# A change to a kernel

A Trainium2 kernel in raw Bass. Each change is traced through the code before it is run; then its result is given, and at the end why.

## The inputs

From the reference program:

~~~python
D_MODEL = 1024
BATCH = 1
SEQ = 512
DEPTH = 2
GRID_W = 64
CTX_LEN = 256
N_MIXERS = 4
KIND_POOL = 0
KIND_CONV = 1
KIND_MLA = 2
KIND_DIFF = 3
ATTN_KINDS = (KIND_MLA, KIND_DIFF)
Q_BLOCK = 128
ROPE_BASE = 10000.0
NORM_EPS = 1e-6
D_FF = 4 * D_MODEL
POOL_WINDOWS = (2, 4, 8, 16)
POOL_GROUP = D_MODEL // len(POOL_WINDOWS)
CONV_WIDTH = 3
MLA_HEADS = D_MODEL // 128
MLA_NOPE = 128
MLA_ROPE = 64
MLA_V = 128
MLA_Q_LORA = 3 * D_MODEL // 8
MLA_KV_LORA = D_MODEL // 4
MLA_SCALE = (MLA_NOPE + MLA_ROPE) ** -0.5
DIFF_HEADS = D_MODEL // 128
DIFF_HEAD_DIM = D_MODEL // (2 * DIFF_HEADS)
DIFF_SCALE = DIFF_HEAD_DIM ** -0.5
kernel_name = "hybrid_interleaved_diffusion_trunk"
_drawn_inputs = setup_inputs
def setup_inputs(seed: int = 0) -> dict:
    key = jax.random.key(seed)
    k = jax.random.split(key, 24)
    def nrm(i, shape, scale):
        return jax.random.normal(k[i], shape, jnp.float32) * scale
    n_pool = len(range(KIND_POOL, DEPTH, N_MIXERS))
    n_conv = len(range(KIND_CONV, DEPTH, N_MIXERS))
    n_mla = len(range(KIND_MLA, DEPTH, N_MIXERS))
    n_diff = len(range(KIND_DIFF, DEPTH, N_MIXERS))
    D = D_MODEL
    return dict(
        x=nrm(0, (BATCH, SEQ, D), 1.0),
        c=nrm(1, (BATCH, D), 1.0),
        ctx=nrm(2, (BATCH, CTX_LEN, D), 1.0),
        c_ctx=nrm(3, (D,), 1.0),
        ada_w=nrm(4, (DEPTH, D, 6 * D), 0.5 * D ** -0.5),
        ada_b=nrm(5, (DEPTH, 6 * D), 0.02),
        norm_g=1.0 + nrm(6, (DEPTH, 4, D), 0.05),
        ffn_w1=nrm(7, (DEPTH, D, D_FF), D ** -0.5),
        ffn_w2=nrm(8, (DEPTH, D_FF, D), D_FF ** -0.5),
        pool_w=nrm(9, (n_pool, len(POOL_WINDOWS), POOL_GROUP, POOL_GROUP), POOL_GROUP ** -0.5),
        pool_scale=1.0 + nrm(10, (n_pool, D), 0.1),
        conv_in_w=nrm(11, (n_conv, D, 3 * D), D ** -0.5),
        conv_w=nrm(12, (n_conv, CONV_WIDTH, D), CONV_WIDTH ** -0.5),
        conv_out_w=nrm(13, (n_conv, D, D), D ** -0.5),
        mla_w_down=nrm(14, (n_mla, D, MLA_Q_LORA + MLA_KV_LORA + MLA_ROPE), D ** -0.5),
        mla_g_q=1.0 + nrm(15, (n_mla, MLA_Q_LORA), 0.05),
        mla_g_kv=1.0 + nrm(16, (n_mla, MLA_KV_LORA), 0.05),
        mla_w_uq=nrm(17, (n_mla, MLA_Q_LORA, MLA_HEADS * (MLA_NOPE + MLA_ROPE)), MLA_Q_LORA ** -0.5),
        mla_w_ukv=nrm(18, (n_mla, MLA_KV_LORA, MLA_HEADS * (MLA_NOPE + MLA_V)), MLA_KV_LORA ** -0.5),
        mla_w_o=nrm(19, (n_mla, MLA_HEADS * MLA_V, D), (MLA_HEADS * MLA_V) ** -0.5),
        diff_w_qkv=nrm(20, (n_diff, D, 3 * D), D ** -0.5),
        diff_lambda=nrm(21, (n_diff, 4, DIFF_HEAD_DIM), 0.1),
        diff_g_subln=1.0 + nrm(22, (n_diff, 2 * DIFF_HEAD_DIM), 0.05),
        diff_w_o=nrm(23, (n_diff, D, D), D ** -0.5),
    )
def setup_inputs(seed=0):
    import zlib
    import numpy as np
    out = dict(_drawn_inputs(seed))
    spreads = {}
    factors = {}
    for name, (base, spread) in spreads.items():
        noise = np.random.default_rng([zlib.crc32(name.encode()), seed]).standard_normal(out[name].shape)
        drawn = base * np.exp(spread * noise) if base else spread * noise
        out[name] = __import__('jax').numpy.asarray(drawn.astype(out[name].dtype))
    for name, factor in factors.items():
        out[name] = (out[name] * factor).astype(out[name].dtype)
    return out
~~~

## The kernel

This version passes the check below. Parts that the changes do not touch are left out, as marked.

~~~python
from contextlib import ExitStack
import concourse.bass as bass
from concourse import mybir
F32 = mybir.dt.float32
F32R = mybir.dt.float32r
ALU = mybir.AluOpType
ACT = mybir.ActivationFunctionType
P = 128
D = 1024
NC = D // P
T = 512
NT = T // P
FF = 4096
EPS = 1e-6
WINDOWS = (2, 4, 8, 16)
GROUP = D // len(WINDOWS)
UK, UN = 4, 512
BANKS = UN // P
QUARTERS = 4
QF = FF // QUARTERS
Q_UNITS = 8
POOL_U = 0
FFN_U = (1, 1 + 4 * Q_UNITS + 16)
CONV_U = 1 + 4 * Q_UNITS
OUT_U = CONV_U + 12
UNITS = FFN_U[1] + 4 * Q_UNITS
RAW_SLOTS = 2
CV_GROUPS = (0, 1, 3, 4)
CV_COLS = (0, 256, 128, 384)
SHIFT_M, SCALE_M, GATE_M, SHIFT_F, SCALE_F, GATE_F = range(6)
FIRST_SEGS = (SCALE_M, SHIFT_M, GATE_M, SCALE_F, SHIFT_F)
LATER_SEGS = 7
ADA_SLOTS = 3
ADA_FIRST = len(FIRST_SEGS) * NC
ADA_DVE = 3 * NC
ADA_Q = 2 * LATER_SEGS
LOOP_Q = QUARTERS - 1
LAST_STEPS = (3, 3, 3, 3, 2, 0, 0, 0)
Y_SLOTS = 2
FIRST_SLOTS = (0, 1, 2, 5, 6) + tuple(a % 5 if a < 4 * NC else a % 3 for a in range(5, ADA_FIRST))
V_ADA_B = 0
V_NORM_G = 2 * 6 * NC
V_POOL = V_NORM_G + 2 * 4 * NC
V_CONV = V_POOL + NC
V_C = V_CONV + 3 * NC
V_END = V_C + NC
R_BANK, R2_BANK, Y_BANK, XV_BANK = 6, 5, (0, 7, 7, 7), (1, 4, 4)
ADA_STEPS = (0, 0, 0, 4, 6, 8, 10, 12, 16)
ROW_BANKS = (6, 3)
def trunk(nc, x, c, ada_w, ada_b, norm_g, ffn_w1, ffn_w2, pool_w, pool_scale, conv_in_w, conv_w, conv_out_w, out):
    with ExitStack() as ctx:
        def sb(name, shape, dt=F32):
            return ctx.enter_context(nc.sbuf_tensor(name, shape, dt))
        def sem(name):
            return ctx.enter_context(nc.semaphore(name))
        xs = sb("xs", [P, NC, T])
        in_hi = sb("in_hi", [P, NC, T], F32R)
        in_lo = sb("in_lo", [P, NC, T], F32R)
        mid_hi = sb("mid_hi", [P, NC, T], F32R)
        mid_lo = sb("mid_lo", [P, NC, T], F32R)
# ... lines 61 to 81 left out
        ps = ctx.enter_context(nc.psum_tensor("ps", [P, 8, T], F32))
# ... lines 83 to 87 left out
        xn_tok = ada_sum[:, 3:7, :]
        h_pool = work[:, :, 2, :]
        x_squares = work[:, :, 2, :]
        bands = sums[:, :, :].rearrange("p a t -> p (a t)").rearrange("p (g t) -> p g t", g=len(WINDOWS))
        ends = [work[:, e, 1, :].rearrange("p (g t) -> p g t", g=len(WINDOWS)) for e in range(2)]
        ada_row = ada_sum[0:1, 3:5, :]
        def ada_slot(a):
            s = FIRST_SLOTS[a]
            if s >= 5:
                return y[:, 2 * s - 6:2 * s - 4, :].rearrange("p a t -> p (a t)")
            return ada_raw[:, s, :] if s < ADA_SLOTS else raw[:, 1, (s - ADA_SLOTS) * D:(s - ADA_SLOTS + 1) * D]
        def ada_value(a):
            return 16 * FIRST_SLOTS[:a + 1].count(FIRST_SLOTS[a])
        flat = ada_sum[:, :, :].rearrange("p s d -> p (s d)")
        cgate = flat[:, 0:2 * T].rearrange("p (s t) -> p s t", s=2)
        cu = flat[:, 2 * T:2 * T + 2 * (T + 2)].rearrange("p (s t) -> p s t", s=2)
        vec_in, out_done = sem("vec_in"), sem("out_done")
        x_in = [sem(f"x_in{j}") for j in range(NT)]
        raw_in = [sem(f"raw_in{s}") for s in range(RAW_SLOTS)]
        ada_in = [sem(f"ada_in{s}") for s in range(max(FIRST_SLOTS) + 1)]
        consts_ready, ident_zero, eps_ready = sem("consts_ready"), sem("ident_zero"), sem("eps_ready")
        vec_turned, vec_ready = sem("vec_turned"), sem("vec_ready")
        exp_ready, silu_step = sem("exp_ready"), sem("silu_step")
        x_turned, x_copied = sem("x_turned"), sem("x_copied")
        w_hi_ready, w_lo_ready, w_lo_by_pool = sem("w_hi_ready"), sem("w_lo_ready"), sem("w_lo_by_pool")
# ... lines 113 to 115 left out
        xn_ready, xn_turned, windowed, window_copied = sem("xn_ready"), sem("xn_turned"), sem("windowed"), sem("window_copied")
        ada_rows, row_copied = sem("ada_rows"), sem("row_copied")
# ... lines 118 to 124 left out
        rms_ready, rcp_ready, diag_ready, bcast_done = sem("rms_ready"), sem("rcp_ready"), sem("diag_ready"), sem("bcast_done")
        y_norm, x_new = sem("y_norm"), sem("x_new")
        h_norm, h_full, h_hi, h_lo = sem("h_norm"), sem("h_full"), sem("h_hi"), sem("h_lo")
# ... lines 128 to 132 left out
        def pair(u):
            return (u - 1) // 2
        def unit_wait(eng, first, pairs):
            if first:
                eng.wait_ge(unit_done, pairs + 1)
            else:
                eng.wait_ge(bank_done, NC + BANKS * (pairs + 1))
        def raw_value(u):
            n = 0
            for v in range(u % 2, u + 1, 2):
                n += 32 if CONV_U <= v < OUT_U and (v - CONV_U) // 2 in CV_GROUPS else 16
            return n
        def col(base, chunk):
            return vec[:, base + chunk:base + chunk + 1]
        GATES = ((0, 2), (0, 5), (1, 2), (1, 5))
        INPUTS = ((0, 3), (1, 0), (1, 3))
        VECTORS = ((0, 0, SCALE_M, 0), (1, 0, SHIFT_M, 1),
# ... lines 150 to 154 left out
        AT_BOUNDARY = ((3, 4, None), (6, 7, 8), (9, 10, 11), (None, None, None))
        GATE_MADE = (3, 6, 9, 12)
        INPUT_MADE = (5, 8, 11)
        SECOND = (None, CONV_U + 1, FFN_U[1] + 1)
        def add_wait(eng, sem_x, value):
            if isinstance(value, int) and value <= 0:
                return
            eng.wait_ge(sem_x, value)
        def split_wait(eng, u, q=0):
            eng.wait_ge(w_lo_ready, q * Q_UNITS + (u + 1))
        def ada_landed(i, last):
            n = [FIRST_SLOTS.count(s) for s in range(ADA_SLOTS)]
            if last:
                return 16 * (n[i % 3] + (LOOP_Q * LATER_SEGS if i % 3 < 2 else 0) + i // 3 + 1)
            return 16 * (n[i % 2] + i // 2 + 1)
        def last_units(j):
            at = sum(LAST_STEPS[:j])
            return range(at, at + LAST_STEPS[j])
        def raw_cols(slot, cols=slice(0, UN)):
            return raw[:, slot, :].rearrange("p (k n) -> p k n", k=UK)[:, :, cols]
        def w_rows(w):
            return w.rearrange("(k p) n -> p k n", p=P)
        @block.sync
        def _(sp):
            sp.dma_start(vec_rows[0:V_NORM_G, 0, :], ada_b.rearrange("l (r p) -> (l r) p", p=P)).then_inc(vec_in, 16)
            at = 0
            for v, n in ((norm_g.rearrange("l g (r p) -> (l g r) p", p=P), V_POOL - V_NORM_G),
                         (pool_scale.rearrange("l (r p) -> (l r) p", p=P), NC),
                         (conv_w.rearrange("l w (r p) -> (l w r) p", p=P), 3 * NC),
                         (c.rearrange("l (r p) -> (l r) p", p=P), NC)):
                sp.dma_start(vec_rows[at:at + n, 1, :], v).then_inc(vec_in, 16)
                at += n
            for j in range(NT):
                sp.dma_start(x_tok[:, j, :], x[0, j * P:(j + 1) * P, :]).then_inc(x_in[j], 16)
            def load_ada(a):
                if FIRST_SLOTS[a] in FIRST_SLOTS[:a]:
                    before = max(b for b in range(a) if FIRST_SLOTS[b] == FIRST_SLOTS[a])
                    if before >= ADA_DVE:
                        sp.wait_ge(ada_rows, before - ADA_DVE + 1)
                    else:
                        sp.wait_ge(ada_used, before + 1)
                seg, k = FIRST_SEGS[a // NC], a % NC
                sp.dma_start(ada_slot(a), ada_w[0, k * P:(k + 1) * P, seg * D:(seg + 1) * D]).then_inc(ada_in[FIRST_SLOTS[a]], 16)
            def load_mlp(layer, q, j):
                u = FFN_U[layer] + j
                if u > 1 or not isinstance(q, int):
                    sp.wait_ge(w_lo_ready, q * Q_UNITS + (u - 1))
                if j < 4:
                    src = ffn_w1[layer, (j % 2) * UK * P:(j % 2 + 1) * UK * P,
                                 bass.ds(q * QF + (j // 2) * UN, UN)]
                else:
                    src = ffn_w2[layer, bass.ds(q * QF + (j % 2) * UK * P, UK * P),
                                 (j // 2 - 2) * UN:(j // 2 - 1) * UN]
                sp.dma_start(raw_cols(u % 2), w_rows(src)).then_inc(raw_in[u % 2], 16)
            for a in range(ADA_SLOTS + Y_SLOTS):
                load_ada(a)
            sp.wait_ge(x_turned, NC)
            sp.wait_ge(x_sq, NT)
            sp.wait_ge(xn_ready, NT)
            for a in range(ADA_SLOTS + Y_SLOTS, 2 * NC):
                load_ada(a)
            sp.dma_start(raw[:, 0, :].rearrange("p (g n) -> p g n", g=2 * len(WINDOWS)),
                         pool_w[0].rearrange("g (k p) n -> p (g k) n", p=P)).then_inc(raw_in[0], 16)
            for a in range(2 * NC, 4 * NC + 3):
                load_ada(a)
            sp.wait_ge(ada_rows, NC)
            load_mlp(0, 0, 0)
            for a in range(4 * NC + 3, ADA_FIRST):
                load_ada(a)
            with sp.Fori(0, LOOP_Q) as q:
                for j in range(1, Q_UNITS):
                    load_mlp(0, q, j)
                load_mlp(0, q + 1, 0)
            for j in range(1, Q_UNITS):
                load_mlp(0, LOOP_Q, j)
            for u in range(CONV_U, FFN_U[1]):
                split_wait(sp, u - 2)
                if u < OUT_U:
                    g, kk = (u - CONV_U) // 2, (u - CONV_U) % 2
                    rows = conv_in_w[0, kk * UK * P:(kk + 1) * UK * P, :]
# ... lines 235 to 239 left out
                    else:
                        n = (g // 3) * UN
                        sp.dma_start(raw_cols(u % 2), w_rows(rows[:, n:n + UN])).then_inc(raw_in[u % 2], 16)
                else:
                    g, kk = (u - OUT_U) // 2, (u - OUT_U) % 2
# ... lines 245 to 249 left out
            for half in range(2):
                for j in range(NT):
                    if half == 1 and j >= 2:
                        sp.wait_ge(out_by_dve, j - 1)
                    else:
                        sp.wait_ge(out_by_act, half * NT + j + 1)
                    sp.dma_start(out[0, j * P:(j + 1) * P, half * T:(half + 1) * T],
                                 x_tok[:, j, half * T:(half + 1) * T]).then_inc(out_done, 16)
            sp.wait_ge(out_done, 16 * 2 * NT)
        @block.tensor
        def _(pe):
# ... lines 261 to 265 left out
                def products(kk, m):
                    n = kk * UN + cols[m]
                    a, b = w_hi[:, u % 2, n:n + P], w_lo[:, u % 2, n:n + P]
                    o = ps[:, banks[m], :]
                    nc.tensor.matmul(o, a, hi[:, chunks[kk], :], start=first and kk == 0, stop=False)
                    nc.tensor.matmul(o, a, lo[:, chunks[kk], :], start=False, stop=False)
                    return nc.tensor.matmul(o, b, hi[:, chunks[kk], :], start=False, stop=not first and kk == UK - 1)
# ... lines 273 to 287 left out
            def mlp_unit(layer, q, j):
                u = FFN_U[layer] + j
                half = UK * (j % 2)
                chunks = [half + kk for kk in range(UK)]
                if j < 4:
                    multiply(u, q, in_hi, in_lo, chunks,
                             lambda kk, n=NC * (1 + 2 * layer) + half: pe.wait_ge(h_lo, n + kk + 1), rows_first=j == 1)
                else:
                    multiply(u, q, mid_hi, mid_lo, chunks,
                             lambda kk, n=layer * QUARTERS * NC + half: pe.wait_ge(hid_lo, q * NC + (n + kk + 1)))
            def stat_cols(bank, at, src):
                for j in range(NT):
                    mm = nc.tensor.matmul(ps[:, bank, at + j:at + j + 1], src[:, j * P:(j + 1) * P], ones[:, 0:1],
                                          start=True, stop=True)
                return mm
            def broadcast(k):
                pe.wait_ge(diag_ready, k)
                nc.tensor.matmul(ps[:, R_BANK if k % 2 else R2_BANK, :], ones[:, :], diag_y if k % 2 else diag_x,
                                 start=True, stop=True).then_inc(bcast_done, 1)
            def reduce_vector(i):
                if i is None:
                    return
                s, _, _, bank = VECTORS[i]
                if s is None:
                    pe.wait_ge(row_copied, 2 * (i - 3) + 2)
                    for m in range(NC):
                        mm = nc.tensor.matmul(ps[:, bank, m:m + 1], ada_row[:, i - 3, m * P:(m + 1) * P], ones[0:1, 0:1],
                                              start=True, stop=True)
                    mm.then_inc(ada_cols, 1)
                    return
                pe.wait_ge(ada_used, NC * (i + 1) if i < 3 else ADA_DVE + QUARTERS * ADA_Q)
                for m in range(NC):
                    mm = nc.tensor.matmul(ps[:, bank, m:m + 1], ada_sum[:, s, m * P:(m + 1) * P], ones[:, 0:1],
                                          start=True, stop=True)
                mm.then_inc(ada_cols, 1)
            def ada_unit(a):
                i, k = a // NC - 3, a % NC
                pe.wait_ge(ada_in[FIRST_SLOTS[a]], ada_value(a))
                for half in range(2):
                    mm = nc.tensor.matmul(ps[0:1, ROW_BANKS[i] + half, :], silu_t[:, 3, k:k + 1],
                                          ada_slot(a)[:, half * T:(half + 1) * T], start=k == 0, stop=k == NC - 1)
                mm.then_inc(ada_rows, 1)
            def boundary(b):
                first, second, third = AT_BOUNDARY[b]
                if b > 0 and first is not None:
                    pe.wait_ge(y_sq, NC * b + 4)
                    pe.wait_ge(v_ready, NC * b + 4)
                    reduce_vector(first)
                pe.wait_ge(v_ready, NC * (b + 1))
                pe.wait_ge(yy_added, (NC - 1) * (b + 1))
                stat_cols(Y_BANK[b], 0, sums[:, 0, :]).then_inc(yy_cols, 1)
                if b > 0:
                    reduce_vector(second)
                if b == 3:
                    broadcast(7)
                    for n in range(NC):
                        pe.wait_ge(x_new, NC * 3 + n + 1)
                        if n == 4:
                            pe.wait_ge(out_by_act, NT)
                        for j in range(NT):
                            tr = nc.tensor.transpose(ps[:, j, (n % 4) * P:(n % 4 + 1) * P], xs[:, n, j * P:(j + 1) * P], ident[:, :])
                        tr.then_inc(out_turned, 1)
                    return
                pe.wait_ge(xv_added, (NC - 1) * (b + 1))
                stat_cols(XV_BANK[b], 0, sums[:, 1, :])
                stat_cols(XV_BANK[b], NT, sums[:, 2, :]).then_inc(xv_cols, 1)
                broadcast(2 * b + 1)
                reduce_vector(third if b > 0 else first)
                broadcast(2 * b + 2)
                if b == 0:
                    reduce_vector(second)
            pe.wait_ge(consts_ready, 2)
            pe.wait_ge(vec_in, 16 * 5)
            for s, (n, at) in enumerate(((V_NORM_G, 0), (V_END - V_NORM_G, V_NORM_G))):
                tr = nc.tensor.transpose(ps[:, 5, at:at + n], vec_rows[0:n, s, :], ident[0:n, 0:n])
            tr.then_inc(vec_turned, 1)
            for j in range(NT):
                pe.wait_ge(x_in[j], 16)
            for n in range(NC):
                if n >= 4:
# ... lines 368 to 373 left out
            for n in range(NC):
                g = n // 2
                if n >= 2:
                    pe.wait_ge(window_copied, n - 1)
                for j in range(NT):
                    own = ends[0][:, g, :] if j == 0 else ends[1][:, g, :] if j == NT - 1 else bands[:, g, P:2 * P]
# ... lines 380 to 388 left out
                if n == 5:
                    pe.wait_ge(x_copied, NC)
                    reduce_vector(0)
            def turn_xn(n):
                if n >= 2:
                    pe.wait_ge(pool_h, n - 1)
                for j in range(NT):
                    tr = nc.tensor.transpose(ps[:, 3 + n % 2, j * P:(j + 1) * P], xn_tok[:, j, n * P:(n + 1) * P], ident[:, :])
                tr.then_inc(xn_turned, 1)
            turn_xn(0)
            turn_xn(1)
            reduce_vector(1)
            pe.wait_ge(w_lo_ready, 1)
            pe.wait_ge(window_copied, NC)
            for n in range(NC):
                if n < 3:
                    turn_xn(2 * n + 2)
                    turn_xn(2 * n + 3)
                if n == 4:
                    reduce_vector(2)
                if n >= 3:
                    pe.wait_ge(y_copied, n - 2)
                g, bank = n // 2, ps[:, n % 3, :]
                for kk in range(2):
                    pe.wait_ge(h_lo, 2 * g + kk + 1)
                    at = (2 * g + kk) * GROUP + (n % 2) * P
                    a, b = w_hi[:, 0, at:at + P], w_lo[:, 0, at:at + P]
                    nc.tensor.matmul(bank, a, in_hi[:, 2 * g + kk, :], start=kk == 0, stop=False)
                    nc.tensor.matmul(bank, a, in_lo[:, 2 * g + kk, :], start=False, stop=False)
                    mm = nc.tensor.matmul(bank, b, in_hi[:, 2 * g + kk, :], start=False, stop=kk == 1)
                mm.then_inc(bank_done, 1)
                for a in range(ADA_STEPS[n], ADA_STEPS[n + 1]):
                    ada_unit(ADA_DVE + a)
            boundary(0)
            with pe.Fori(0, LOOP_Q) as q:
                for j in range(Q_UNITS):
                    mlp_unit(0, q, j)
            for j in range(Q_UNITS):
                if j == 6:
                    pe.wait_ge(y_sum, NC * LOOP_Q + 1)
                    reduce_vector(5)
                mlp_unit(0, LOOP_Q, j)
            boundary(1)
            for g in range(6):
                for kk in (0, 1):
                    multiply(CONV_U + 2 * g + kk, 0, in_hi, in_lo, [UK * kk + i for i in range(UK)],
                             lambda i, n=NC * 2 + UK * kk: pe.wait_ge(h_lo, n + i + 1), rows_first=g == 0,
                             cols=CV_COLS if g in CV_GROUPS else None)
            for g in range(2):
# ... lines 438 to 446 left out
        def _(act):
            def split_hi(u, q=0):
                raw_at = raw_value(u + Q_UNITS * q) if isinstance(q, int) else q * (16 * Q_UNITS // 2) + raw_value(u)
                act.wait_ge(raw_in[u % 2], raw_at)
                if u == 2:
                    act.wait_ge(bank_done, NC)
                elif u > 2:
                    unit_wait(act, (u - 3) % 2 == 0, q * (Q_UNITS // 2) + pair(u - 2))
                nc.scalar.activation(w_hi[:, u % 2, :], raw[:, u % 2, :], ACT.Copy).then_inc(w_hi_ready, 1)
            def finish(b, n, src, scale=1.0):
                layer, g = GATES[b]
                if n >= 3:
                    act.wait_ge(xv_added if b < 3 else yy_added, (NC - 1) * b + n - 2)
                to = sums if n == 0 else work[:, n % 2]
                nc.scalar.activation(to[:, 0, :], src, ACT.Square, scale=scale).then_inc(y_sq, 1)
                if b == 0:
                    nc.scalar.activation(y[:, n, :], src, ACT.Copy, scale=scale).then_inc(y_copied, 1)
                    act.wait_ge(y_copied, n + 1)
                    src = y[:, n, :]
                act.wait_ge(y_sq, NC * b + n + 1)
                act.wait_ge(mod_ready, GATE_MADE[b])
                nc.scalar.activation(y[:, n, :], src, ACT.Copy, scale=mod[:, layer, g, n:n + 1]).then_inc(v_ready, 1)
                if b < 3:
                    act.wait_ge(v_ready, NC * b + n + 1)
                    nc.scalar.activation(to[:, 2, :], y[:, n, :], ACT.Square).then_inc(v_sq, 1)
            def root(k):
                if k % 2:
                    act.wait_ge(yy_cols, k // 2 + 1)
                    to, src = rms_y, ps[:, Y_BANK[k // 2], 0:NT]
                else:
                    if k == 0:
                        act.wait_ge(x_sq, NT)
                    else:
                        act.wait_ge(xx_ready, k // 2)
                    to, src = rms_x, xx[:, :]
                nc.scalar.activation(to[:, 0, :], src, ACT.Sqrt, bias=eps[:, 0:1], scale=1.0 / D).then_inc(rms_ready, 1)
            def load_ada(q, units, slots):
                for i in units:
                    act.wait_ge(ada_used, q * ADA_Q + ADA_DVE + (i + 1 - slots if i >= slots else 0))
                    seg, kk = i % LATER_SEGS, i // LATER_SEGS
                    rows = bass.ds(q * 2 * P + kk * P, P)
                    src = (ada_w[0, rows, GATE_F * D:(GATE_F + 1) * D] if seg == 0 else
                           ada_w[1, rows, (seg - 1) * D:seg * D])
                    act.dma_start(ada_raw[:, i % slots, :], src).then_inc(ada_in[i % slots], 16)
            def hidden(layer, q, j):
                for m in range(BANKS):
                    n = BANKS * (j // 2) + m
                    i = layer * QUARTERS * NC + n
                    act.wait_ge(bank_done, q * (BANKS * Q_UNITS // 2) + (NC + BANKS * pair(FFN_U[layer] + j) + m + 1))
                    if i >= 2:
                        act.wait_ge(hid_lo, q * NC + (i - 1))
                    nc.scalar.activation(relu[:, n % 2, :], ps[:, BANKS * (j // 2) + m, :], ACT.Relu).then_inc(relu_done, 1)
                    act.wait_ge(relu_done, q * NC + (i + 1))
                    nc.scalar.activation(mid_hi[:, n, :], relu[:, n % 2, :], ACT.Square).then_inc(hid_hi, 1)
# ... lines 501 to 523 left out
                        elif not last and j + 1 < LATER_SEGS:
                            load_ada(q, (2 * j + 2, 2 * j + 3), 2)
                        elif not last and j + 1 == Q_UNITS:
                            load_ada(q + 1, (0, 1), 2)
            def boundary(b):
                root(2 * b + 1)
                if b == 3:
                    for half in range(2):
                        for j in range(NT - 2 * half):
                            act.wait_ge(out_turned, 4 * (half + 1))
                            nc.scalar.activation(x_tok[:, j, half * T:(half + 1) * T], ps[:, j, :], ACT.Copy).then_inc(out_by_act, 1)
                    return
                split_hi(1 if b == 0 else SECOND[b])
                root(2 * b + 2)
                layer, a = INPUTS[b]
                act.wait_ge(mod_ready, INPUT_MADE[b])
                for n in range(NC):
                    act.wait_ge(h_norm, NC * b + n + 1)
                    nc.scalar.activation(y[:, n, :], y[:, n, :], ACT.Identity, bias=mod[:, layer, a + 1, n:n + 1],
                                         scale=mod[:, layer, a, n:n + 1]).then_inc(h_full, 1)
                    act.wait_ge(h_full, NC * b + n + 1)
                    nc.scalar.activation(in_hi[:, n, :], y[:, n, :], ACT.Copy).then_inc(h_hi, 1)
                    if b == 0 and n == 3:
                        split_hi(2)
            def copy_row(i):
                act.wait_ge(ada_rows, NC * (i + 1))
                for half in range(2):
                    nc.scalar.activation(ada_row[:, i, half * T:(half + 1) * T], ps[0:1, ROW_BANKS[i] + half, :],
                                         ACT.Copy).then_inc(row_copied, 1)
            act.wait_ge(vec_turned, 1)
            nc.scalar.activation(vec[:, :], ps[:, 5, 0:V_END], ACT.Copy).then_inc(vec_ready, 1)
            act.wait_ge(vec_ready, 1)
            nc.scalar.activation(silu_t[:, 0, :], vec[:, V_C:V_END], ACT.Exp, scale=-1.0).then_inc(exp_ready, 1)
            act.wait_ge(eps_ready, 1)
            for j in range(NT):
# ... lines 559 to 563 left out
            for n in range(NC):
                act.wait_ge(x_turned, n + 1)
                nc.scalar.activation(xs[:, n, :], ps[:, n % 4, :], ACT.Copy).then_inc(x_copied, 1)
            for n in range(NC):
                act.wait_ge(windowed, n + 1)
                if n == NC - 2 * Y_SLOTS:
                    act.wait_ge(ada_used, ADA_SLOTS + Y_SLOTS)
                nc.scalar.activation(y[:, n, :], ps[:, 6 + n % 2, :], ACT.Copy).then_inc(window_copied, 1)
            split_hi(POOL_U)
            act.wait_ge(mod_ready, 2)
            act.wait_ge(mean_scale, 1)
            for i in range(NC + 1):
                if i < NC:
                    act.wait_ge(window_copied, i + 1)
                    nc.scalar.activation(y[:, i, :], y[:, i, :], ACT.Identity, bias=mod[:, 0, 1, i:i + 1],
                                         scale=a_by_w[:, i:i + 1]).then_inc(pool_mean, 1)
                    act.wait_ge(xn_turned, i + 1)
                    if i >= 2:
                        act.wait_ge(pool_diff, i - 1)
                    nc.scalar.activation(h_pool[:, i % 2, :], ps[:, 3 + i % 2, :], ACT.Identity, bias=mod[:, 0, 1, i:i + 1],
                                         scale=mod[:, 0, 0, i:i + 1]).then_inc(pool_h, 1)
                if i >= 1:
                    n = i - 1
                    act.wait_ge(pool_diff, i)
                    nc.scalar.activation(in_hi[:, n, :], y[:, n, :], ACT.Copy).then_inc(h_hi, 1)
            for i in range(NC):
                act.wait_ge(bank_done, i + 1)
                finish(0, i, ps[:, i % 3, :], col(V_POOL, i))
            copy_row(0)
            copy_row(1)
            boundary(0)
            act.wait_ge(ada_rows, 2 * NC)
            load_ada(0, (0, 1), 2)
            with act.Fori(0, LOOP_Q) as q:
                mlp_quarter(0, q)
            mlp_quarter(0, LOOP_Q, last=True)
            boundary(1)
            for g in range(6):
                u = CONV_U + 2 * g
                split_hi(u + 2)
                if g in CV_GROUPS:
                    for p in (0, 1):
# ... lines 606 to 632 left out
        def _(dve):
            def split_lo(u, q=0):
                dve.wait_ge(w_hi_ready, q * Q_UNITS + (u + 1))
                nc.vector.tensor_tensor(w_lo[:, u % 2, :], raw[:, u % 2, :], w_hi[:, u % 2, :].bitcast(F32), ALU.subtract).then_inc(w_lo_ready, 1)
            def first_ada(a):
                s, k = a // NC, a % NC
                dve.wait_ge(ada_in[FIRST_SLOTS[a]], ada_value(a))
                if k:
                    dve.wait_ge(ada_used, a)
                    nc.vector.scalar_tensor_tensor(out=ada_sum[:, s, :], in0=ada_slot(a), scalar=silu_t[:, 3, k:k + 1],
                                                   in1=ada_sum[:, s, :], op0=ALU.mult, op1=ALU.add).then_inc(ada_used, 1)
                else:
                    nc.vector.tensor_scalar(ada_sum[:, s, :], ada_slot(a), silu_t[:, 3, 0:1], None, ALU.mult).then_inc(ada_used, 1)
            def later_ada(q, units, last):
                dve.wait_ge(sums_zero, 1)
                for i in units:
                    slots = 3 if last else 2
                    dve.wait_ge(ada_in[i % slots], (0 if last else q * (16 * LATER_SEGS)) + ada_landed(i, last))
                    dve.wait_ge(ada_used, q * ADA_Q + (ADA_DVE + i - LATER_SEGS + 1))
                    k, s = q * 2 + i // LATER_SEGS, i % LATER_SEGS
                    nc.vector.scalar_tensor_tensor(out=ada_sum[:, s, :], in0=ada_raw[:, i % slots, :], scalar=silu_t[:, 3, bass.ds(k, 1)],
                                                   in1=ada_sum[:, s, :], op0=ALU.mult, op1=ALU.add).then_inc(ada_used, 1)
            made = [0]
            def make_mod(i):
                if i is None:
                    return
                _, layer, seg, bank = VECTORS[i]
                dve.wait_ge(ada_cols, i + 1)
                src = ps[:, bank, 0:NC]
                bias = vec[:, V_ADA_B + (layer * 6 + seg) * NC:V_ADA_B + (layer * 6 + seg + 1) * NC]
                mlp = seg >= SHIFT_F
                if seg in (SHIFT_M, SHIFT_F):
                    nc.vector.tensor_tensor(mod[:, layer, 3 * mlp + 1, :], src, bias, ALU.add).then_inc(mod_ready, 1)
                    return
                nc.vector.tensor_tensor(mod_t[:, layer, seg, :], src, bias, ALU.add).then_inc(mod_step, 1)
                made[0] += 1
                dve.wait_ge(mod_step, made[0])
                gate = seg in (GATE_M, GATE_F)
                g = V_NORM_G + (layer * 4 + 2 * mlp + gate) * NC
                nc.vector.scalar_tensor_tensor(out=mod[:, layer, 3 * mlp + 2 * gate, :], in0=mod_t[:, layer, seg, :],
                                               scalar=0.0 if gate else 1.0, in1=vec[:, g:g + NC], op0=ALU.add,
                                               op1=ALU.mult).then_inc(mod_ready, 1)
            def reciprocal_rms(k):
                rms, diag = (rms_y, diag_y) if k % 2 else (rms_x, diag_x)
                dve.wait_ge(rms_ready, k + 1)
                nc.vector.reciprocal(rms[:, 1, :], rms[:, 0, :]).then_inc(rcp_ready, 1)
                dve.wait_ge(rcp_ready, k + 1)
                for j in range(NT):
                    op = nc.vector.tensor_scalar(diag[:, j, :], ident[:, :], rms[:, 1, j:j + 1], None, ALU.mult)
                op.then_inc(diag_ready, 1)
            def add_squares(n, ready, value, before):
                dve.wait_ge(ready, value)
                add_wait(dve, yy_added, before)
                nc.vector.tensor_tensor(sums[:, 0, :], sums[:, 0, :], work[:, n % 2, 0, :], ALU.add).then_inc(yy_added, 1)
            def finish(b, n):
                if n >= 1:
                    add_squares(n, y_sq, NC * b + n + 1, (NC - 1) * b + n - 1)
                if b == 3:
                    return
                to = sums if n == 0 else work[:, n % 2]
                dve.wait_ge(v_ready, NC * b + n + 1)
                nc.vector.tensor_tensor(to[:, 1, :], xs[:, n, :], y[:, n, :], ALU.mult).then_inc(xv_ready, 1)
                if n >= 1:
                    dve.wait_ge(v_sq, NC * b + n + 1)
                    dve.wait_ge(xv_ready, NC * b + n + 1)
                    add_wait(dve, xv_added, (NC - 1) * b + n - 1)
                    nc.vector.tensor_tensor(sums[:, 1:3, :], sums[:, 1:3, :], work[:, n % 2, 1:3, :], ALU.add).then_inc(xv_added, 1)
            def new_xx(b):
                r = rms_y[:, 1, :]
                dve.wait_ge(xv_cols, b + 1)
                nc.vector.tensor_tensor(xx_t[:, 0, :], ps[:, XV_BANK[b], NT:2 * NT], r, ALU.mult).then_inc(xx_step, 1)
                dve.wait_ge(xx_step, 4 * b + 1)
                nc.vector.scalar_tensor_tensor(out=xx_t[:, 1, :], in0=ps[:, XV_BANK[b], 0:NT], scalar=2.0, in1=xx_t[:, 0, :],
                                               op0=ALU.mult, op1=ALU.add).then_inc(xx_step, 1)
                dve.wait_ge(xx_step, 4 * b + 2)
                nc.vector.tensor_tensor(xx_t[:, 2, :], xx_t[:, 1, :], r, ALU.mult).then_inc(xx_step, 1)
                dve.wait_ge(xx_step, 4 * b + 3)
                nc.vector.tensor_tensor(xx_t[:, 3, :], xx_t[:, 2, :], xx[:, :], ALU.add).then_inc(xx_step, 1)
                dve.wait_ge(xx_step, 4 * b + 4)
                nc.vector.tensor_scalar(xx[:, :], xx_t[:, 3, :], 0.0, None, ALU.max).then_inc(xx_ready, 1)
            def boundary(b):
                first, second, third = AT_BOUNDARY[b]
                reciprocal_rms(2 * b + 1)
                if b < 3:
                    if b > 0:
                        make_mod(first)
                        make_mod(second)
                    new_xx(b)
                    reciprocal_rms(2 * b + 2)
                    make_mod(third if b > 0 else first)
                dve.wait_ge(bcast_done, 2 * b + 1)
                for i in range(NC + 4):
                    if i < NC:
                        nc.vector.tensor_tensor(y[:, i, :], y[:, i, :], ps[:, R_BANK, :], ALU.mult).then_inc(y_norm, 1)
                    if 1 <= i <= NC:
                        n = i - 1
                        dve.wait_ge(y_norm, NC * b + n + 1)
                        nc.vector.tensor_tensor(xs[:, n, :], xs[:, n, :], y[:, n, :], ALU.add).then_inc(x_new, 1)
                    if b == 3:
                        continue
                    if 2 <= i <= NC + 1:
                        n = i - 2
                        if n == 0:
                            dve.wait_ge(bcast_done, 2 * b + 2)
                        dve.wait_ge(x_new, NC * b + n + 1)
                        nc.vector.tensor_tensor(y[:, n, :], xs[:, n, :], ps[:, R2_BANK, :], ALU.mult).then_inc(h_norm, 1)
                    if i >= 4:
                        n = i - 4
                        dve.wait_ge(h_hi, NC * (b + 1) + n + 1)
                        nc.vector.tensor_tensor(in_lo[:, n, :], y[:, n, :], in_hi[:, n, :].bitcast(F32), ALU.subtract).then_inc(h_lo, 1)
                    if b == 0 and i == 1:
                        make_mod(second)
                    if i in ((4, 10) if b == 0 else (6,)):
                        dve.wait_ge(w_lo_by_pool, b + 1 + (b > 0 or i == 10))
                        nc.vector.tensor_copy(note[:, 1:2], note[:, 0:1]).then_inc(w_lo_ready, 1)
                if b == 3:
                    for j in (2, 3):
                        dve.wait_ge(out_turned, NC)
                        nc.vector.tensor_copy(x_tok[:, j, T:2 * T], ps[:, j, :]).then_inc(out_by_dve, 1)
            def hidden(layer, q, j):
                for m in range(BANKS):
                    n = BANKS * (j // 2) + m
                    i = layer * QUARTERS * NC + n
                    dve.wait_ge(hid_hi, q * NC + (i + 1))
                    nc.vector.tensor_tensor(relu[:, n % 2, :], relu[:, n % 2, :], relu[:, n % 2, :], ALU.mult).then_inc(hid_sq, 1)
                    dve.wait_ge(hid_sq, q * NC + (i + 1))
                    nc.vector.tensor_tensor(mid_lo[:, n, :], relu[:, n % 2, :], mid_hi[:, n, :].bitcast(F32), ALU.subtract).then_inc(hid_lo, 1)
            def mlp_quarter(layer, q, last=False):
                b = 1 + 2 * layer
                for j in range(Q_UNITS):
# ... lines 763 to 765 left out
                    if j in (5, 7):
                        dve.wait_ge(y_zero, layer + 1)
                        for m in range(BANKS):
                            n = BANKS * (j // 2 - 2) + m
                            dve.wait_ge(bank_done, q * (BANKS * Q_UNITS // 2) + (NC + BANKS * pair(u) + m + 1))
                            nc.vector.tensor_tensor(y[:, n, :], y[:, n, :], ps[:, BANKS * (j // 2 - 2) + m, :], ALU.add).then_inc(y_sum, 1)
                            if last and n > 4:
                                finish(b, n - 1)
# ... lines 774 to 790 left out
            dve.wait_ge(exp_ready, 1)
            nc.vector.tensor_scalar(silu_t[:, 1, :], silu_t[:, 0, :], 1.0, None, ALU.add).then_inc(silu_step, 1)
            dve.wait_ge(silu_step, 1)
            nc.vector.reciprocal(silu_t[:, 2, :], silu_t[:, 1, :]).then_inc(silu_step, 1)
            dve.wait_ge(silu_step, 2)
            nc.vector.tensor_tensor(silu_t[:, 3, :], silu_t[:, 2, :], vec[:, V_C:V_END], ALU.mult).then_inc(silu_step, 1)
            dve.wait_ge(silu_step, 3)
            dve.wait_ge(rms_ready, 1)
            nc.vector.reciprocal(rms_x[:, 1, :], rms_x[:, 0, :]).then_inc(rcp_ready, 1)
            dve.wait_ge(rcp_ready, 1)
            for j in range(NT):
                dve.wait_ge(x_in[j], 16)
                nc.vector.tensor_scalar(xn_tok[:, j, :], x_tok[:, j, :], rms_x[:, 1, j:j + 1], None, ALU.mult).then_inc(xn_ready, 1)
            for a in range(2 * NC):
                first_ada(a)
# ... lines 806 to 812 left out
            for i in range(NC + 2):
                if 1 <= i <= NC:
                    n = i - 1
                    dve.wait_ge(pool_h, i)
                    nc.vector.tensor_tensor(y[:, n, :], y[:, n, :], h_pool[:, n % 2, :], ALU.subtract).then_inc(pool_diff, 1)
                if i >= 2:
                    n = i - 2
                    dve.wait_ge(h_hi, i - 1)
                    nc.vector.tensor_tensor(in_lo[:, n, :], y[:, n, :], in_hi[:, n, :].bitcast(F32), ALU.subtract).then_inc(h_lo, 1)
                if i < NC:
                    first_ada(2 * NC + i)
# ... lines 824 to 832 left out
            for g in range(6):
                u = CONV_U + 2 * g
                split_lo(u + 2)
                if g in CV_GROUPS:
                    for p in (0, 1):
                        n = 2 * CV_GROUPS.index(g) + p
                        dve.wait_ge(bank_done, NC + BANKS * pair(u) + 2 * p + 2)
                        dve.wait_ge(c_copied, n + 1)
                        nc.vector.tensor_tensor(cu[:, p, 1:T + 1], cgate[:, p, :], ps[:, BANKS * (g % 2) + 2 * p + 1, :], ALU.mult).then_inc(cu_ready, 1)
                        dve.wait_ge(z_mid, n + 1)
                        nc.vector.scalar_tensor_tensor(out=y[:, n, :], in0=cu[:, p, 0:T], scalar=col(V_CONV, n), in1=y[:, n, :],
                                                       op0=ALU.mult, op1=ALU.add).then_inc(z_left, 1)
                        dve.wait_ge(z_left, n + 1)
                        nc.vector.scalar_tensor_tensor(out=y[:, n, :], in0=cu[:, p, 2:T + 2], scalar=col(V_CONV + 2 * NC, n), in1=y[:, n, :],
                                                       op0=ALU.mult, op1=ALU.add).then_inc(z_ready, 1)
                else:
                    for m in range(BANKS):
                        n = BANKS * (g // 3) + m
                        dve.wait_ge(bank_done, NC + BANKS * pair(u) + m + 1)
                        dve.wait_ge(z_ready, n + 1)
                        nc.vector.tensor_tensor(y[:, n, :], y[:, n, :], ps[:, BANKS * (g % 2) + m, :], ALU.mult).then_inc(gated, 1)
                        dve.wait_ge(g_hi, n + 1)
                        nc.vector.tensor_tensor(mid_lo[:, n, :], y[:, n, :], mid_hi[:, n, :].bitcast(F32), ALU.subtract).then_inc(g_lo, 1)
                split_lo(u + 3)
            for g in range(2):
# ... lines 858 to 877 left out
            def step(op):
                steps[0] += 1
                op.then_inc(bands_step, 1)
                pool.wait_ge(bands_step, steps[0])
            def split_lo(u):
                pool.wait_ge(w_hi_ready, u + 1)
                nc.gpsimd.tensor_tensor(w_lo[:, u % 2, :], raw[:, u % 2, :], w_hi[:, u % 2, :].bitcast(F32), ALU.subtract).then_inc(w_lo_by_pool, 1)
# ... lines 885 to 914 left out
_INS = ['x', 'c', 'ada_w', 'ada_b', 'norm_g', 'ffn_w1', 'ffn_w2', 'pool_w', 'pool_scale', 'conv_in_w', 'conv_w', 'conv_out_w']
def kernel(**inputs):
# ... lines 917 to 922 left out
    for name in _INS:
        a = _np.ascontiguousarray(inputs[name])
        arrays[f"in_{name}_dram"] = a
        args.append(nc.dram_tensor(f"in_{name}_dram", a.shape, _mybir.dt.from_np(a.dtype), kind="ExternalInput").ap())
    args.append(nc.dram_tensor("out_dram", (1, T, D), _mybir.dt.float32, kind="ExternalOutput").ap())
# ... lines 928 to 931 left out
~~~

## The check

Each version is built for the chip and then run in the instruction-level simulator with its race detector on. The run must end, and the outputs must be finite and agree with the reference within bounds. A version can fail by a data race, a semaphore race, a deadlock, NaN or inf, wrong values, a read of memory that it has not written, or a refusal by the build. The simulator fills memory that was never written with NaN and refuses most reads of bytes that still belong to an earlier tile. The race detector takes semaphore waits and drains, with what follows from them, as order. Queue order serves between TensorE's matmuls and transposes, except in the row-tile case below; on another engine it does not order a compute instruction's write after an earlier compute instruction's read, whatever the distance. It also counts as data races, when nothing orders them, two engines on one PSUM bank and 32-partition quadrant, reads included; two matmuls from different row tiles of one tiling mode into one bank and quadrant; and two Pool instructions in which different Q7 cores both read or both write the same 16 partitions, the cores being counted from each operand's start partition. A wait on an engine's compute instruction covers its earlier compute instructions. Most reads of SBUF or PSUM bytes last written under another tensor's name are refused, padding included.

## Change 1, to the kernel above

~~~diff
--- before.py
+++ after.py
@@ -36,8 +36,10 @@
 ADA_Q = 2 * LATER_SEGS
 LOOP_Q = QUARTERS - 1
 LAST_STEPS = (3, 3, 3, 3, 2, 0, 0, 0)
+ADA_ORDER = (*range(2 * NC), *range(ADA_DVE, ADA_DVE + 4), *range(2 * NC, ADA_DVE), *range(ADA_DVE + 4, ADA_FIRST))
 Y_SLOTS = 2
-FIRST_SLOTS = (0, 1, 2, 5, 6) + tuple(a % 5 if a < 4 * NC else a % 3 for a in range(5, ADA_FIRST))
+ORDER_SLOTS = (0, 1, 2, 5, 6) + tuple(i % 5 if i < 4 * NC else i % 3 for i in range(5, ADA_FIRST))
+FIRST_SLOTS = tuple(ORDER_SLOTS[ADA_ORDER.index(a)] for a in range(ADA_FIRST))
 V_ADA_B = 0
 V_NORM_G = 2 * 6 * NC
 V_POOL = V_NORM_G + 2 * 4 * NC
@@ -45,7 +47,7 @@
 V_C = V_CONV + 3 * NC
 V_END = V_C + NC
 R_BANK, R2_BANK, Y_BANK, XV_BANK = 6, 5, (0, 7, 7, 7), (1, 4, 4)
-ADA_STEPS = (0, 0, 0, 4, 6, 8, 10, 12, 16)
+ADA_STEPS = (2, 2, 3, 5, 6, 8, 10, 12, 16)
 ROW_BANKS = (6, 3)
 def trunk(nc, x, c, ada_w, ada_b, norm_g, ffn_w1, ffn_w2, pool_w, pool_scale, conv_in_w, conv_w, conv_out_w, out):
     with ExitStack() as ctx:
@@ -97,7 +99,7 @@
                 return y[:, 2 * s - 6:2 * s - 4, :].rearrange("p a t -> p (a t)")
             return ada_raw[:, s, :] if s < ADA_SLOTS else raw[:, 1, (s - ADA_SLOTS) * D:(s - ADA_SLOTS + 1) * D]
         def ada_value(a):
-            return 16 * FIRST_SLOTS[:a + 1].count(FIRST_SLOTS[a])
+            return 16 * ORDER_SLOTS[:ADA_ORDER.index(a) + 1].count(FIRST_SLOTS[a])
         flat = ada_sum[:, :, :].rearrange("p s d -> p (s d)")
         cgate = flat[:, 0:2 * T].rearrange("p (s t) -> p s t", s=2)
         cu = flat[:, 2 * T:2 * T + 2 * (T + 2)].rearrange("p (s t) -> p s t", s=2)
@@ -186,9 +188,10 @@
                 at += n
             for j in range(NT):
                 sp.dma_start(x_tok[:, j, :], x[0, j * P:(j + 1) * P, :]).then_inc(x_in[j], 16)
-            def load_ada(a):
-                if FIRST_SLOTS[a] in FIRST_SLOTS[:a]:
-                    before = max(b for b in range(a) if FIRST_SLOTS[b] == FIRST_SLOTS[a])
+            def load_ada(i):
+                a = ADA_ORDER[i]
+                if ORDER_SLOTS[i] in ORDER_SLOTS[:i]:
+                    before = ADA_ORDER[max(b for b in range(i) if ORDER_SLOTS[b] == ORDER_SLOTS[i])]
                     if before >= ADA_DVE:
                         sp.wait_ge(ada_rows, before - ADA_DVE + 1)
                     else:
@@ -215,11 +218,11 @@
                 load_ada(a)
             sp.dma_start(raw[:, 0, :].rearrange("p (g n) -> p g n", g=2 * len(WINDOWS)),
                          pool_w[0].rearrange("g (k p) n -> p (g k) n", p=P)).then_inc(raw_in[0], 16)
-            for a in range(2 * NC, 4 * NC + 3):
+            for a in range(2 * NC, 4 * NC + 2):
                 load_ada(a)
-            sp.wait_ge(ada_rows, NC)
+            sp.wait_ge(ada_rows, max(a for a in ADA_ORDER[:4 * NC] if FIRST_SLOTS[a] >= ADA_SLOTS) - ADA_DVE + 1)
             load_mlp(0, 0, 0)
-            for a in range(4 * NC + 3, ADA_FIRST):
+            for a in range(4 * NC + 2, ADA_FIRST):
                 load_ada(a)
             with sp.Fori(0, LOOP_Q) as q:
                 for j in range(1, Q_UNITS):
@@ -352,7 +355,8 @@
                 stat_cols(XV_BANK[b], 0, sums[:, 1, :])
                 stat_cols(XV_BANK[b], NT, sums[:, 2, :]).then_inc(xv_cols, 1)
                 broadcast(2 * b + 1)
-                reduce_vector(third if b > 0 else first)
+                if b > 0:
+                    reduce_vector(third)
                 broadcast(2 * b + 2)
                 if b == 0:
                     reduce_vector(second)
@@ -398,13 +402,17 @@
             turn_xn(0)
             turn_xn(1)
             reduce_vector(1)
+            pe.wait_ge(window_copied, NC)
+            ada_unit(ADA_DVE)
+            turn_xn(2)
+            ada_unit(ADA_DVE + 1)
+            turn_xn(3)
             pe.wait_ge(w_lo_ready, 1)
-            pe.wait_ge(window_copied, NC)
             for n in range(NC):
-                if n < 3:
-                    turn_xn(2 * n + 2)
-                    turn_xn(2 * n + 3)
-                if n == 4:
+                if n < 2:
+                    turn_xn(2 * n + 4)
+                    turn_xn(2 * n + 5)
+                if n == 3:
                     reduce_vector(2)
                 if n >= 3:
                     pe.wait_ge(y_copied, n - 2)
@@ -419,6 +427,8 @@
                 mm.then_inc(bank_done, 1)
                 for a in range(ADA_STEPS[n], ADA_STEPS[n + 1]):
                     ada_unit(ADA_DVE + a)
+                if n == NC - 1:
+                    reduce_vector(3)
             boundary(0)
             with pe.Fori(0, LOOP_Q) as q:
                 for j in range(Q_UNITS):
@@ -533,7 +543,10 @@
                             act.wait_ge(out_turned, 4 * (half + 1))
                             nc.scalar.activation(x_tok[:, j, half * T:(half + 1) * T], ps[:, j, :], ACT.Copy).then_inc(out_by_act, 1)
                     return
-                split_hi(1 if b == 0 else SECOND[b])
+                if b == 0:
+                    copy_row(1)
+                else:
+                    split_hi(SECOND[b])
                 root(2 * b + 2)
                 layer, a = INPUTS[b]
                 act.wait_ge(mod_ready, INPUT_MADE[b])
@@ -543,7 +556,7 @@
                                          scale=mod[:, layer, a, n:n + 1]).then_inc(h_full, 1)
                     act.wait_ge(h_full, NC * b + n + 1)
                     nc.scalar.activation(in_hi[:, n, :], y[:, n, :], ACT.Copy).then_inc(h_hi, 1)
-                    if b == 0 and n == 3:
+                    if b == 0 and n == 1:
                         split_hi(2)
             def copy_row(i):
                 act.wait_ge(ada_rows, NC * (i + 1))
@@ -589,8 +602,9 @@
             for i in range(NC):
                 act.wait_ge(bank_done, i + 1)
                 finish(0, i, ps[:, i % 3, :], col(V_POOL, i))
-            copy_row(0)
-            copy_row(1)
+                if i == 5:
+                    copy_row(0)
+                    split_hi(1)
             boundary(0)
             act.wait_ge(ada_rows, 2 * NC)
             load_ada(0, (0, 1), 2)
@@ -721,30 +735,32 @@
                     reciprocal_rms(2 * b + 2)
                     make_mod(third if b > 0 else first)
                 dve.wait_ge(bcast_done, 2 * b + 1)
-                for i in range(NC + 4):
-                    if i < NC:
-                        nc.vector.tensor_tensor(y[:, i, :], y[:, i, :], ps[:, R_BANK, :], ALU.mult).then_inc(y_norm, 1)
-                    if 1 <= i <= NC:
-                        n = i - 1
-                        dve.wait_ge(y_norm, NC * b + n + 1)
-                        nc.vector.tensor_tensor(xs[:, n, :], xs[:, n, :], y[:, n, :], ALU.add).then_inc(x_new, 1)
+                def normed(n):
+                    nc.vector.tensor_tensor(y[:, n, :], y[:, n, :], ps[:, R_BANK, :], ALU.mult).then_inc(y_norm, 1)
+                def low(n):
+                    dve.wait_ge(h_hi, NC * (b + 1) + n + 1)
+                    nc.vector.tensor_tensor(in_lo[:, n, :], y[:, n, :], in_hi[:, n, :].bitcast(F32), ALU.subtract).then_inc(h_lo, 1)
+                normed(0)
+                for n in range(NC):
+                    dve.wait_ge(y_norm, NC * b + n + 1)
+                    nc.vector.tensor_tensor(xs[:, n, :], xs[:, n, :], y[:, n, :], ALU.add).then_inc(x_new, 1)
+                    if n + 1 < NC:
+                        normed(n + 1)
                     if b == 3:
                         continue
-                    if 2 <= i <= NC + 1:
-                        n = i - 2
-                        if n == 0:
-                            dve.wait_ge(bcast_done, 2 * b + 2)
-                        dve.wait_ge(x_new, NC * b + n + 1)
-                        nc.vector.tensor_tensor(y[:, n, :], xs[:, n, :], ps[:, R2_BANK, :], ALU.mult).then_inc(h_norm, 1)
-                    if i >= 4:
-                        n = i - 4
-                        dve.wait_ge(h_hi, NC * (b + 1) + n + 1)
-                        nc.vector.tensor_tensor(in_lo[:, n, :], y[:, n, :], in_hi[:, n, :].bitcast(F32), ALU.subtract).then_inc(h_lo, 1)
-                    if b == 0 and i == 1:
+                    if n == 0:
+                        dve.wait_ge(bcast_done, 2 * b + 2)
+                    dve.wait_ge(x_new, NC * b + n + 1)
+                    nc.vector.tensor_tensor(y[:, n, :], xs[:, n, :], ps[:, R2_BANK, :], ALU.mult).then_inc(h_norm, 1)
+                    if b == 0 and n == 0:
                         make_mod(second)
-                    if i in ((4, 10) if b == 0 else (6,)):
-                        dve.wait_ge(w_lo_by_pool, b + 1 + (b > 0 or i == 10))
+                    if n > 0:
+                        low(n - 1)
+                    if n in ((0, 6) if b == 0 else (4,)):
+                        dve.wait_ge(w_lo_by_pool, b + 1 + (b > 0 or n == 6))
                         nc.vector.tensor_copy(note[:, 1:2], note[:, 0:1]).then_inc(w_lo_ready, 1)
+                if b < 3:
+                    low(NC - 1)
                 if b == 3:
                     for j in (2, 3):
                         dve.wait_ge(out_turned, NC)
~~~

### Trace

1. The hunks, in order.
- Constants: `ADA_ORDER` places units 24..27 before 16..23. `ORDER_SLOTS` gives a slot per load position, and `FIRST_SLOTS` becomes a per-unit lookup.
- `ADA_STEPS` becomes (2, 2, 3, 5, 6, 8, 10, 12, 16), which sets where PE runs its row units (banks 6/7 and 3/4, semaphore `ada_rows`).
- `ada_value`: the `ada_in` count now follows load order.
- `load_ada(i)` on sync: it takes a position, and waits on `ada_rows` or `ada_used` for the slot's previous user.
- Sync main: positions 16..33, a new `ada_rows` wait, `load_mlp(0,0,0)` into raw slot 1, then 34..39.
- PE boundary 0: `reduce_vector(first)` is removed.
- PE before the pool products: units 24 and 25 and `turn_xn(2)`, `turn_xn(3)` move forward. `reduce_vector(2)` goes to n == 3, and `reduce_vector(3)` goes after n == 7.
- ACT: `copy_row(1)` moves into boundary 0, `copy_row(0)` and `split_hi(1)` go after finish 5, and `split_hi(2)` goes to n == 1.
- DVE boundary: the loop is restructured into `normed`, x_new, h_norm, `low`, with the same semaphores.

2. The order table. Positions 0..15 are units 0..15, positions 16..19 are units 24..27, positions 20..27 are units 16..23, and positions 28..39 are units 28..39. Slots for positions 16..31 are i % 5:
- unit 24 slot 1, 25 slot 2, 26 slot 3, 27 slot 4;
- unit 16 slot 0, 17 slot 1, 18 slot 2, 19 slot 3, 20 slot 4, 21 slot 0, 22 slot 1, 23 slot 2;
- unit 28 slot 3, 29 slot 4, 30 slot 0, 31 slot 1.

Positions 32..39 are i % 3: slots 2, 0, 1, 2, 0, 1, 2, 0.

3. Waits in `load_ada`, from `before`:
- Unit 16 waits `ada_used` 16.
- Unit 17 (slot 1, after 24) waits `ada_rows` 1.
- Unit 18 (after 25) waits `ada_rows` 2.
- Unit 19 (after 26) waits `ada_rows` 3.
- Unit 20 (after 27) waits `ada_rows` 4.
- Units 21, 22, 23 wait `ada_used` 17, 18, 19.
- Units 28, 29 wait `ada_used` 20, 21.

So DVE inputs now depend on PE's progress. Does PE's progress depend on the DVE steps that come after them?

4. PE's order of units. Units 24 and 25 run before the product loop. In the loop, `range(ADA_STEPS[n], ADA_STEPS[n + 1])` gives n=0: range(2,2), none; n=1: range(2,3), unit 26; n=2: range(3,5), units 27 and 28; n=3: unit 29; n=4: 30, 31; n=5: 32, 33; n=6: 34, 35; n=7: 36..39. Each group follows the products of that n, which wait `pe.wait_ge(h_lo, 2 * g + kk + 1)`: h_lo 1, 2 for n = 0, 1; h_lo 3, 4 for n = 2, 3.

5. DVE's order in the pool loop. At trip i it does pool_diff i, then for i >= 2 the `in_lo` write that raises `h_lo` to i-1, then `first_ada(2 * NC + i)`.
- i=0: unit 16, needs only `ada_used` 16; it proceeds.
- i=1: unit 17, needs `ada_rows` 1. Unit 24 on PE needs `window_copied` 8 and `ada_used` 16 through `reduce_vector(1)`; both are available.
- i=2: h_lo 1, then unit 18, needs `ada_rows` 2. Unit 25 follows `turn_xn(2)`, which needs pool_h 1; available.
- i=3: h_lo 2, then unit 19, needs `ada_rows` 3. Unit 26 follows product n=1, which needs h_lo 2, already issued in this trip; it proceeds.
- i=4: h_lo 3, then unit 20, needs `ada_rows` 4. Unit 27 follows product n=2, which needs h_lo 3 and then h_lo 4.

6. Who raises `h_lo` to 4? Only DVE trip i=5 (n = 3), after `first_ada(20)` of trip i=4 in the same in-order stream. `first_ada(20)` begins with `dve.wait_ge(ada_in[FIRST_SLOTS[a]], ada_value(a))`. Slot 4 appears in `ORDER_SLOTS[:25]` at positions 9, 14, 19 and 24, since position 4 is slot 6. The value is 64, and before position 24's DMA the semaphore holds 48.

7. Does position 24's DMA have another way out? Sync stands at `sp.wait_ge(ada_rows, 27 - 24 + 1)` = 4. `ada_rows` is raised in `ada_unit` alone among the printed lines, and it stands at 3 until unit 27. PE stands at the kk = 1 wait of product n=2 for h_lo 4. DVE stands at `ada_in[4]` >= 64. The ring is PE to DVE (h_lo 4), DVE to sync's DMA (`ada_in[4]` 64), sync to PE (`ada_rows` 4). No timing alters it, since each wait comes before its counterpart's increment in program order. Lines 806 to 812 and 824 to 832 lie outside this trip sequence and cannot come between trips 4 and 5. In the earlier kernel unit 20 used slot 0 after unit 15, which needed only `ada_used` 16, so this dependence is new.

8. Remaining places, briefly. `load_mlp(0,0,0)` overwrites raw slot 1, which holds ada slots 3 and 4. The last users are units 28 and 29; the max is 29, so the wait is `ada_rows` 6, which closes it. For the early units, bank 6/7 was read by the window copies, and `pe.wait_ge(window_copied, NC)` now stands before unit 24.

9. Unit 32 at n=5 writes banks 3 and 4, last read for pool_h 7 and 8. `pe.wait_ge(y_copied, 3)` refers to an ACT instruction after the whole pool_h loop, and a wait on an engine's compute instruction covers its earlier compute instructions, so the banks are free.

10. `copy_row(0)` after finish 5 needs `ada_rows` 8, unit 31 at n=4; PE n=5 does not need finish 5, so no ring arises. `reduce_vector(2)` at n=3 needs `ada_used` 24, from DVE trip 7, which needs no PE product beyond unit 27; only the ring already found stops it. `reduce_vector(3)` needs `row_copied` 2. Its bank is in left-out VECTORS lines and is not judged.

11. The DVE boundary loop: `low(n - 1)` waits `h_hi` for a chunk whose h_norm was issued one trip earlier, and ACT's `split_hi(2)` at n=1 waits for raw_in, bank_done NC and no later DVE work in print. The note copy at n=0 waits `w_lo_by_pool` 1, fed by the earlier `split_hi(1)`. The Pool lines are left out. No failure earlier than the ring appears.

12. Weighing: the ring of step 7 is met in the pool phase, before boundary 0, on every schedule. The expected outcome is that the run stops with PE waiting for h_lo 4, DVE for `ada_in[4]` 64 and sync for `ada_rows` 4: a deadlock.

Verdict before the run: it deadlocks (chance of passing: 3 in 100).

### Result

The version deadlocked.

~~~text
DeadlockException: Deadlock detected!
simulate(): machine quiescent with 51 timeline(s) still parked — deadlock:
  core 0 I-105: parked on SemWait { wait: SyncWait { sync_type: semaphore, id: 140, ant_name: Some("ada_rows"), wait_mode: sem_ge_imm, wait_value: Some(3), wait_reg: None }, receive_overhead_ns: 0 }
  core 0 I-3095: parked on SemWait { wait: SyncWait { sync_type: semaphore, id: 145, ant_name: Some("pool_diff"), wait_mode: sem_ge_imm, wait_value: Some(4), wait_reg: None }, receive_overhead_ns: 8 }
  core 0 I-4273: parked on SemWait { wait: SyncWait { sync_type: semaphore, id: 111, ant_name: Some("ada_in3"), wait_mode: sem_ge_imm, wait_value: Some(64), wait_reg: None }, receive_overhead_ns: 11 }
  core 0 I-5549: parked on SemWait { wait: SyncWait { sync_type: semaphore, id: 124, ant_name: Some("w_hi_ready"), wait_mode: sem_ge_imm, wait_value: Some(2), wait_reg: None }, receive_overhead_ns: 35 }
[cut]
~~~

## Trying a fix

The message parks a load on `ada_rows` 3 (unit 19, behind unit 26), ACT on `pool_diff` 4 and DVE on `ada_in3` 64. The PE line is likely in the cut part. Step 5 missed this ring: product n=1 stands behind `turn_xn(7)`, which needs `pool_h` 6. ACT gives that only after `pool_diff` 4, and DVE trip 4 follows `first_ada(19)`. Unit 26 comes after product n=1, so `ada_rows` stays 2. `ADA_STEPS` set this off, together with `ADA_ORDER`. Steps 5 to 7 found the same slip one unit later: unit 27 behind `h_lo` 4. One repair is to run both units before PE needs `pool_h` 6 or `h_lo` 4. After product n=0 is such a place, and it keeps the new order.

~~~diff
--- before.py
+++ after.py
@@ -48,5 +48,5 @@
 V_END = V_C + NC
 R_BANK, R2_BANK, Y_BANK, XV_BANK = 6, 5, (0, 7, 7, 7), (1, 4, 4)
-ADA_STEPS = (2, 2, 3, 5, 6, 8, 10, 12, 16)
+ADA_STEPS = (2, 4, 4, 5, 6, 8, 10, 12, 16)
 ROW_BANKS = (6, 3)
 def trunk(nc, x, c, ada_w, ada_b, norm_g, ffn_w1, ffn_w2, pool_w, pool_scale, conv_in_w, conv_w, conv_out_w, out):
~~~

Product n=0 needs `pool_h` 4 and `h_lo` 2, both raised before `first_ada(19)`. Units 26 and 27 were loaded behind `ada_used` 14 and 15, so `ada_rows` reaches 4 and frees units 19 and 20. Unit 28 stays at n=2, and all 16 units still run once, in order. The main risk lies in what the ring hid: the bank of `reduce_vector(3)`, left-out Pool lines, and the earlier `split_hi(1)`. A pass is likelier than not. Chance of passing: 77 in 100.

The patched version passed the check.

The pass confirms that the patch cures both rings, the one met and the one hidden behind it. `reduce_vector(3)`, the left-out Pool lines and the earlier `split_hi(1)` raised no fault in this run; the patched version was not run on a chip. It adds no wait and undoes no other line. It gives up only the later places of units 26 and 27: products n=1 and n=2 now queue behind both. No other printed place needs mending.

## Why change 1 failed

The rule that decides the case comes from the code: each engine meets its waits in program order, so a wait can hold back an increment that has nothing to do with it. A ring closes when each member's increment lies behind its own wait. Before the change, units 16 to 23 reused slots last read by the Vector engine, and the row units came after them in load order. These are real semaphore waits, so a chip would hang too (not run).

The trace in hindsight. The outcome was right but by a wrong cause: steps 5 to 7 built a ring on unit 27, while the run stopped on unit 26.

- Step 5, "it proceeds" (i=3), is false: it counts product n=1's `h_lo` wait and leaves out `turn_xn(7)`, which comes first.
- Step 7, "it stands at 3 until unit 27", is false: `ada_rows` stops at 2. The places it gives for sync, PE and DVE are false too, since PE never reaches product n=2.
- Step 10, "only the ring already found stops it", is false: the unit 26 ring stops it first.
- Step 11, "No failure earlier than the ring appears", is false for the same reason.
- Step 12 says that the ring of step 7 is met on every schedule, with PE waiting for `h_lo` 4, DVE for `ada_in[4]` 64 and sync for `ada_rows` 4. The run stopped at other waits.

The unit 27 ring is sound arithmetic but was never reached. The patched version lacks it, because unit 27 runs right after product n=0. Step 10 left the bank of `reduce_vector(3)` open, and the patched version still makes that call.

To carry over. When a reordered load reuses a slot last read by another engine, list every wait ahead of that reader in its own queue, transposes as well as products, and trace each back to the engine that consumes the new load.
